# A change to a kernel

A Trainium2 kernel in Tile for eight cores. Each change is traced through the code before it is run; then its result is given, and at the end why.

## The inputs

From the reference program:

~~~python
D_MODEL = 1024
BATCH = 1
SEQ = 512
DEPTH = 2
GRID_W = 64
CTX_LEN = 256
HG_WIDTH = D_MODEL // 2
HG_HEADS = HG_WIDTH // 128
HG_DK = HG_WIDTH // HG_HEADS
HG_DV = HG_DK
ML_WIDTH = D_MODEL - HG_WIDTH
ML_HEADS = 4
ML_DK = ML_WIDTH // ML_HEADS // 2
ML_DV = ML_WIDTH // ML_HEADS
ML_CONV = 3
MIX_WIDTH = HG_WIDTH + ML_WIDTH
PROJ_DIM = 5 * HG_WIDTH + 2 * ML_HEADS * ML_DK + 2 * ML_WIDTH + 4 * ML_HEADS
CHUNK = 64
D_FF = 2816
N_EXPERTS = 8
TOP_K = 2
D_EXPERT = D_FF // TOP_K
DEEPNORM_ALPHA = (2 * DEPTH) ** 0.25
DEEPNORM_BETA = (8 * DEPTH) ** -0.25
LN_EPS = 1e-5
RMS_EPS = 1e-6
kernel_name = "hgrn2_mlstm_hybrid_dit_moe"
_drawn_inputs = setup_float32
def setup_float32(seed: int = 0) -> dict:
    key = jax.random.key(0)
    ks = jax.random.split(key, 24)
    nrm = jax.random.normal
    f32 = jnp.float32
    n_dense = (DEPTH + 1) // 2
    n_moe = DEPTH // 2
    d_in = D_MODEL ** -0.5
    ig_b = 0.1 * nrm(ks[10], (DEPTH, 2, 1, ML_HEADS), f32)
    fg_b = jnp.linspace(3.0, 6.0, ML_HEADS, dtype=f32) + 0.1 * nrm(ks[11], (DEPTH, 2, 1, ML_HEADS), f32)
    return {
        "x": nrm(ks[0], (BATCH, SEQ, D_MODEL), f32),
        "c": nrm(ks[1], (BATCH, D_MODEL), f32),
        "ctx": nrm(ks[2], (BATCH, CTX_LEN, D_MODEL), f32),
        "c_ctx": nrm(ks[3], (D_MODEL,), f32),
        "w_ada": 0.5 * d_in * nrm(ks[4], (DEPTH, D_MODEL, 6 * D_MODEL), f32),
        "b_ada": 0.02 * nrm(ks[5], (DEPTH, 6 * D_MODEL), f32),
        "w_in": d_in * nrm(ks[6], (DEPTH, D_MODEL, PROJ_DIM), f32),
        "ml_conv_w": (ML_CONV ** -0.5) * nrm(ks[7], (DEPTH, ML_CONV, 2 * ML_HEADS * ML_DK), f32),
        "ml_conv_b": 0.02 * nrm(ks[8], (DEPTH, 2 * ML_HEADS * ML_DK), f32),
        "hg_lower_bound": 0.1 * nrm(ks[9], (DEPTH, 2, HG_WIDTH), f32),
        "ml_gate_bias": jnp.concatenate([ig_b, fg_b], axis=2),
        "hg_norm": 1.0 + 0.05 * nrm(ks[12], (DEPTH, HG_HEADS, HG_DV), f32),
        "ml_norm": 1.0 + 0.05 * nrm(ks[13], (DEPTH, ML_HEADS, ML_DV), f32),
        "w_out": DEEPNORM_BETA * (MIX_WIDTH ** -0.5) * nrm(ks[14], (DEPTH, MIX_WIDTH, D_MODEL), f32),
        "ln_g": 1.0 + 0.05 * nrm(ks[15], (DEPTH, 2, D_MODEL), f32),
        "ln_b": 0.02 * nrm(ks[16], (DEPTH, 2, D_MODEL), f32),
        "ffn_w_gate_up": d_in * nrm(ks[17], (n_dense, D_MODEL, 2 * D_FF), f32),
        "ffn_w_down": DEEPNORM_BETA * (D_FF ** -0.5) * nrm(ks[18], (n_dense, D_FF, D_MODEL), f32),
        "router_w": d_in * nrm(ks[19], (n_moe, D_MODEL, N_EXPERTS), f32),
        "router_b": 0.01 * nrm(ks[20], (n_moe, N_EXPERTS), f32),
        "moe_w_gate_up": d_in * nrm(ks[21], (n_moe, N_EXPERTS, D_MODEL, 2 * D_EXPERT), f32),
        "moe_w_down": DEEPNORM_BETA * (D_EXPERT ** -0.5) * nrm(ks[22], (n_moe, N_EXPERTS, D_EXPERT, D_MODEL), f32),
    }
def setup_float32(seed=0):
    import zlib
    import numpy as np
    out = dict(_drawn_inputs(seed))
    spreads = {}
    factors = {'ctx': 6.237,
     'c_ctx': 4.363,
     'b_ada': 4.366,
     'ml_conv_b': 8.0,
     'hg_lower_bound': 23.779,
     'hg_norm': 8.0,
     'ml_norm': 8.0,
     'router_b': 47.431}
    for name, (base, spread) in spreads.items():
        noise = np.random.default_rng([zlib.crc32(name.encode()), seed]).standard_normal(out[name].shape)
        drawn = base * np.exp(spread * noise) if base else spread * noise
        out[name] = __import__('jax').numpy.asarray(drawn.astype(out[name].dtype))
    for name, factor in factors.items():
        out[name] = (out[name] * factor).astype(out[name].dtype)
    return out
def setup_inputs():
    return {k: jnp.asarray(v).astype(jnp.bfloat16) for k, v in setup_float32(0).items()}
~~~

## The kernel

This version passes the check below. Parts that the changes do not touch are left out, as marked.

~~~python
import contextlib
import ml_dtypes
import numpy as np
import concourse.bass as bass
import concourse.tile as tile
from concourse import mybir
F32 = mybir.dt.float32
BF = mybir.dt.bfloat16
U8 = mybir.dt.uint8
ALU = mybir.AluOpType
AF = mybir.ActivationFunctionType
RG = [list(range(8))]
ALPHA = 4.0 ** 0.25
LN_EPS = 1e-5
RMS_EPS = 1e-6
T = 768
LN32 = float(np.log(32.0))
MASKED = (1, 2, 4, 8)
SCAN = (
    """
ms K K2 f F pp:1 O z q c:0 qu:1 qk:1 ku:2 proj:2:0 w:0 l0:0 l0:1 qu:2 mg:0 ku:3
proj:2:1:0 qk:2 w:1 cv:0
lm:1 proj:2:1:1 qu:3 w:2 mg:1 ku:4
lm:2 p:0 qk:3 qu:4 mg:2 cm:0 v:0 cv:1 ku:5 O2:0
lm:3 p:5 c:1 qk:4 qu:5 mg:3 v:1 cs:0 vc:0 cm:1 ku:6 O2:1
lm:4 p:1 qk:5 qu:6 c:4 mg:4 v:2 vc:1 cs:1 ku:7
# ... lines 27 to 33 stand in the diff
proj:2:1:0 qk:2 w:1 cv:0
lm:1 proj:2:1:1 qu:3 w:2 mg:1 ku:4
lm:2 p:0 qk:3 qu:4 mg:2 cm:0 v:0 cv:1 ku:5
lm:3 p:5 c:1 qk:4 qu:5 mg:3 v:1 cs:0 vc:0 cm:1 ku:6
lm:4 p:1 qk:5 qu:6 c:4 mg:4 v:2 vc:1 cs:1 ku:7
# ... lines 39 to 45 stand in the diff
    mybir.EngineType.PE,
    mybir.EngineType.Activation,
    mybir.EngineType.DVE,
    mybir.EngineType.Pool,
    mybir.EngineType.SP,
}
DIRECT = (16, 32, 64)
def input_shard_spec():
    return {
        "w_ada": (None, None, ("core_a", "core_b", "hbm")),
        "b_ada": (None, ("core_a", "core_b", "hbm")),
        "hg_lower_bound": (None, "hbm", ("core_a", "core_b")),
        "ml_gate_bias": (None, "hbm", None, ("core_a", "core_b")),
        "moe_w_gate_up": (None, ("core_a", "core_b", "hbm"), None, None),
        "moe_w_down": (None, ("core_a", "core_b", "hbm"), None, None),
    }
def _consts(nc):
    eye = np.eye(128, dtype=np.float32)
    own = np.zeros((128, 128), np.float32)
    part = 0
    for nts in ((0, 1), (2, 3, 4, 5)):
        for ab in range(2):
            for nt in nts:
                for q in range(8):
                    own[part, 16 * nt + 8 * ab + (7 - q if ab else q)] = 1.0
# ... lines 71 to 108 left out
def kernel(tc, ins, outs):
# ... lines 110 to 119 left out
    with es:
        P1 = es.enter_context(tc.tile_pool(name="consts", bufs=1))
        W = es.enter_context(tc.tile_pool(name="weights", bufs=1))
        FW = es.enter_context(tc.tile_pool(name="ffnw", bufs=7))
# ... lines 124 to 129 left out
        V, S, G, TE, SP = nc.vector, nc.scalar, nc.gpsimd, nc.tensor, nc.sync
        def mm(out, lhsT, rhs, start, stop, **kw):
            TE.matmul(out=out, lhsT=lhsT, rhs=rhs, start=start, stop=stop, **kw)
        def gate(dst, src):
            G.tensor_copy(dst, src)
# ... lines 135 to 137 left out
        def busy(n, w, p=None):
            p = lv("busy") if p is None else p
            for _ in range(n):
# ... lines 141 to 145 left out
        def chunk(name):
            return FW.tile([128, 6144], BF, name=name, tag="ch")
        vrA = P1.tile([28, 128], BF, name="vrA")
        SP.dma_start(out=vrA[8:16, :], in_=ins["c_ctx"][:].rearrange("(k p) -> k p", p=128))
        S.dma_start(out=vrA[0:8, :], in_=ins["c"][0].rearrange("(k p) -> k p", p=128))
        fx = P1.tile([128, 2, 128], BF, name="fx")
        SP.dma_start(out=fx[:], in_=c_fixed[:, :, :])
        S.dma_start(out=vrA[16:28, :], in_=ins["b_ada"][:, :].rearrange("l (k p) -> (l k) p", p=128))
        wada = [chunk("wada0")]
        wsrc = ins["w_ada"][0].rearrange("(k p) n -> p k n", p=128)
        wdst = wada[0][:].rearrange("p (k n) -> p k n", k=8)
        SP.dma_start(out=wdst, in_=wsrc)
        xt = A.tile([128, 6, 1024], BF, name="xt", tag="xt")
        SP.dma_start(out=xt[:, 0:2, :], in_=ins["ctx"][0].rearrange("(t p) f -> p t f", p=128))
        SP.dma_start(out=xt[:, 2:6, :], in_=ins["x"][0].rearrange("(t p) f -> p t f", p=128))
# ... lines 161 to 179 left out
        def load_a(l, after=None):
            w = ins["w_in"][l].rearrange("(k p) n -> p k n", p=128)
            wA = W.tile([128, 8, 3, 128], BF, name=f"wA{l}", tag="wA")
            wV = W.tile([128, 8, 258], BF, name=f"wV{l}", tag="wV")
            gate(wA[0:1, 0, 0, 0:1], after)
            SP.dma_start(out=wA[:, :, 0, :], in_=w[:, :, bass.ds(512 + 512 * d + 128 * h, 128)])
            return wA, wV
        def load_b(l, wA, wV, after=None):
            w = ins["w_in"][l].rearrange("(k p) n -> p k n", p=128)
            if after is not None:
                gate(wA[0:1, 0, 1, 0:1], after)
            SP.dma_start(out=wA[:, :, 1, :], in_=w[:, :, bass.ds(128 * h, 128)])
            for g in range(2):
                SP.dma_start(
                    out=wV[:, :, 256 + g : 257 + g],
                    in_=w[:, :, bass.ds(3584 + 8 * d + h + 4 * g, 1)],
                    allow_slow_non_contiguous=True,
                )
            SP.dma_start(out=wA[:, :, 2, 0:64], in_=w[:, :, bass.ds(2560 + 64 * h, 64)])
            SP.dma_start(out=wA[:, :, 2, 64:128], in_=w[:, :, bass.ds(2816 + 64 * h, 64)])
            SP.dma_start(out=wV[:, :, 0:128], in_=w[:, :, bass.ds(1536 + 128 * h, 128)])
            SP.dma_start(out=wV[:, :, 128:256], in_=w[:, :, bass.ds(3072 + 128 * h, 128)])
        def load_g(l, after=None):
            w = ins["w_in"][l].rearrange("(k p) n -> p k n", p=128)
            wG = W.tile([128, 8, 2, 512], BF, name=f"wG{l}", tag="wG")
            if after is not None:
                gate(wG[0:1, 0, 0, 0:1], after)
            SP.dma_start(out=wG[:, :, 0, :], in_=w[:, :, 2048:2560])
# ... lines 208 to 217 stand in the diff
        def load_ffn(c, after=None):
            ch = chunk("ffc")
            if after is not None:
                gate(ch[0:1, 0:1], after)
            gu = ch[:, 0:4096].rearrange("p (k g n) -> p k g n", k=8, g=2)
            wd = ch[:, 4096:6144].rearrange("p (k n) -> p k n", k=2)
            SP.dma_start(out=gu[:, :, 0, :], in_=fsrc[:, :, 256 * c : 256 * c + 256])
            SP.dma_start(out=gu[:, :, 1, :], in_=fsrc[:, :, 2816 + 256 * c : 3072 + 256 * c])
            SP.dma_start(out=wd, in_=dsrc[:, 2 * c : 2 * c + 2, :])
            return gu, wd
        onesf = P1.tile([128, 128], F32, name="onesf")
        G.memset(onesf[:], 1.0)
        epsc = P1.tile([128, 2], F32, name="epsc")
        V.memset(epsc[:, 0:1], LN_EPS)
        V.memset(epsc[:, 1:2], RMS_EPS)
        def warm(func, src):
            dm = A.tile([1, 1], F32, name="dm", tag="dm", bufs=4)
            S.activation(dm[:], src, func, bias=epsc[0:1, 0:1], scale=0.0)
        warm(AF.Tanh, epsc[0:1, 0:1])
        vcA = P1.tile([128, 28], F32, name="vcA")
        pva = ps("pva")
        mm(pva[:, 0:28], vrA[:], idb[0:28, 0:28], True, True)
        V.tensor_copy(vcA[:], pva[:, 0:28])
        sg = P1.tile([128, 16], F32, name="sg")
        S.activation(sg[:], pva[:, 0:16], AF.Tanh, scale=0.5)
# ... lines 243 to 274 left out
        with tc.collective(replica_groups=RG, shared_outs=[malls[0][:]], sems=1) as cc:
            (recv,) = cc.sems
            inc = cc.remote_dma_broadcast_einops(malls[0][:], mrow0[:], remote_sem=recv, repeat="R p f -> S p R f")
            lwa = load_a(0, mrow0[0:1, 0:1])
            cc.wait_inc(recv, inc, acquire=[malls[0][:]])
        cf = P1.tile([128, 385], F32, name="cf")
        G.dma_start(out=cf[:], in_=c_f32[:, :])
        idf, upper, negm = cf[:, 0:128], cf[:, 128:256], cf[:, 256:384]
        mk = P1.tile([128, 6, 128], U8, name="mk")
        G.dma_start(out=mk[:], in_=c_mask[:, :, :])
        load_b(0, *lwa, malls[0][0:1, 0, 0:1])
        xo = A.tile([96, 1024], BF, name="xo", tag="xo")
        row = 0
        for name, nt in (("ctx", 2), ("x", 4)):
            for off in (8 * pid, (7 - pid) * 8 + 64):
                G.dma_start(
                    out=xo[row : row + 8 * nt, :],
                    in_=ins[name][0].rearrange("(t r) f -> t r f", t=nt)[:, bass.ds(off, 8), :],
                )
                row += 8 * nt
        wG = load_g(0)
        selt = P1.tile([128, 8], F32, name="selt")
        rb = P1.tile([128, 8], BF, name="rb")
        rw = P1.tile([128, 8, 8], BF, name="rw")
        wada.append(chunk("wada1"))
        SP.dma_start(
            out=wada[1][:].rearrange("p (k n) -> p k n", k=8), in_=ins["w_ada"][1].rearrange("(k p) n -> p k n", p=128)
        )
# ... lines 303 to 308 stand in the diff
        def mbc(l, c, m, k0, k1, n):
            return modc[l][:, c, 8 * m + k0 : 8 * m + k1].unsqueeze(2).to_broadcast([128, k1 - k0, n])
        hT = A.tile([128, 8, T], BF, name="hT", tag="hT")
        mods_recv(0)
        gbf = P1.tile([128, 2, 2], F32, name="gbf")
        vc = P1.tile([128, 90], F32, name="vc")
        rwf = P1.tile([128, 8, 8], F32, name="rwf")
        upb = P1.tile([128, 128], BF, name="upb")
        oml1 = P1.tile([128, 1], F32, name="oml1")
        kfc = P1.tile([128, 2, 4], F32, name="kfc")
        for x, v in enumerate((-0.25, 0.25, 0.5, 0.5)):
            V.memset(kfc[:, 0, x : x + 1], v)
        hnorm = P1.tile([128, 16], F32, name="hnorm")
        tapc = P1.tile([128, 2, 3], F32, name="tapc")
        tapt = P1.tile([128, 2, 3], F32, name="tapt")
        def column_consts():
            pvc = lv("pvc")
            mm(pvc[:, 0:90], vrB[:], idb[0:90, 0:90], True, True)
            V.tensor_copy(vc[:], pvc[:, 0:90])
            V.tensor_copy(gbf[:], gb[:])
            V.tensor_sub(oml1[:], vc[:, 80:81], vc[:, 81:82])
        def tap_consts():
            for l in range(2):
                c0, c2 = vc[:, 82 + 3 * l : 83 + 3 * l], vc[:, 84 + 3 * l : 85 + 3 * l]
                for o, x, y in ((0, c0, c2), (2, c2, c0)):
                    G.tensor_scalar_mul(tapc[:, l, o : o + 1], x, ds2[:, 0:1])
                    G.tensor_scalar(tapt[:, l, o : o + 1], y, ds2[:, 1:2], tapc[:, l, o : o + 1], ALU.mult, ALU.add)
                G.tensor_copy(tapt[:, l, 1:2], vc[:, 83 + 3 * l : 84 + 3 * l])
            G.tensor_sub(su6[:], upper[0:6, 0:6], idf[0:6, 0:6])
        su6 = P1.tile([6, 6], F32, name="su6")
        def late_consts():
# ... lines 340 to 345 left out
            G.tensor_scalar_mul(hnorm[:], vc[:, 64:80], 0.5)
# ... lines 347 to 349 left out
        def own_tokens():
            for half in range(2):
                pxo = ps("pxo")
                for k in range(4):
                    mm(pxo[:, 96 * k : 96 * k + 96], xo[:, 512 * half + 128 * k : 512 * half + 128 * k + 128], ownp[0:96, 0:96], True, True)
                V.tensor_copy(xrt[:, 4 * half : 4 * half + 4, :], pxo[:, 0:384].rearrange("p (k t) -> p k t", k=4))
# ... lines 356 to 365 left out
        def lncol(l, i):
            o = (l * 2 + i) * 8
            return vc[:, o : o + 8], vc[:, 32 + o : 40 + o]
# ... lines 369 to 380 left out
        def layer_norm(xr, pv, l, m, i, nctx, ntok):
# ... lines 382 to 385 left out
            for half in range(2):
                k0, k1 = 4 * half, 4 * half + 4
                if nctx:
                    V.tensor_tensor(u[:, k0:k1, 0:nctx], pv[half][:, :, 0:nctx], mbc(l, 1, m, k0, k1, nctx), ALU.mult)
                V.tensor_tensor(
                    u[:, k0:k1, nctx:ntok], pv[half][:, :, nctx:ntok], mbc(l, 0, m, k0, k1, ntok - nctx), ALU.mult
# ... lines 392 to 396 left out
            for half in range(2):
                for c, src in ((0, ub), (1, us)):
                    for k in range(4 * half, 4 * half + 4):
                        mm(
                            pst[:, 128 * c : 128 * c + ntok],
                            onesb[:],
                            src[:, k, 0:ntok],
# ... lines 404 to 414 left out
            S.activation(t0, t0, AF.Sqrt, bias=epsc[:, 0:1])
            if (l, i) != (1, 1):
                warm(AF.Tanh, t0[0:1, 0:1])
# ... lines 418 to 462 left out
        xg = None
        for l in range(2):
            wA, wV = lwa
# ... lines 466 to 478 left out
            def turn(k, part):
                a, b = ((0, 2), (2, 6))[part]
                p = ph[k, part] = (ps if part else lv)("ph")
                for lt in range(a, b):
                    nat = pick(lt, 1 - lt if lt < 2 else 7 - lt)
                    src, f0 = (xg[k // 4], 128 * (k % 4)) if l else (xt, 128 * k)
                    lh = src[:, bass.ds(nat, 1), f0 : f0 + 128].rearrange("p o f -> p (o f)")
# ... lines 486 to 496 left out
            def first_proj(k):
                for i in range(2):
                    mm(sh["p", 0, i][:, 0:384], wA[:, k, 0, :], hT[:, k, 384 * i : 384 * i + 384], k == 0, k == 7)
# ... lines 500 to 535 left out
            gt = A.tile([128, 8, 96], F32, name="gt", tag="gt")
            snd = A.tile([128, 8, 2 * ntok], BF, name="snd", tag="snd")
            otok = A.tile([128, 6, 128], BF, name="otok", tag="otok")
            stb = A.tile([128, 5, 128], BF, name="stb", tag="stb")
            sts = [A.tile([128, 128], F32, name=f"st{x}", tag=f"st{x}") for x in range(2)]
            sv = snd[:].rearrange("p s (y t a q) -> p s y t a q", y=2, t=nto, a=2)
# ... lines 542 to 552 left out
            def proj(j, i, part=None):
# ... lines 554 to 557 left out
                for k in range(8) if part is None else range(4 * part, 4 * part + 4):
                    mm(p[:, 0 : b - a], wA[:, k, j, :], hT[:, k, a:b], k == 0, k == 7)
            def proj_both(j):
                for i in range(2):
                    sh["p", j, i] = ps("pj")
                for k in range(8):
                    for i in range(2):
                        a, b = seg(i)
                        mm(sh["p", j, i][:, 0 : b - a], wA[:, k, j, :], hT[:, k, a:b], k == 0, k == 7)
# ... lines 567 to 596 left out
            def halves(t, hh, half, start):
                return t[:, start:T].rearrange("p (b two e) -> p b two e", two=2, e=hh)[:, :, half, :]
# ... lines 599 to 617 left out
            def kstep(x):
# ... lines 619 to 621 left out
                kv = halves(Kf, hh, 0, 0)
                G.tensor_tensor(kv, kv, fv[:, :, 1].unsqueeze(2).to_broadcast([128, nb, hh]), ALU.mult)
# ... lines 624 to 633 left out
            def first_mm(g):
                if g == 0:
                    sh["pl", 0] = [lv("pl") for _ in GO]
# ... lines 637 to 643 left out
            def levelmm(x):
# ... lines 645 to 647 left out
                if not direct or hh == DIRECT[0]:
                    sh["pl", x] = [lv("pl") for _ in GO]
# ... lines 650 to 672 left out
            def gates_mm():
                pgz = ps("pgz")
                for lt in range(6):
                    for k in range(8):
                        mm(pgz[:, 2 * lt : 2 * lt + 2], hT[:, k, 128 * lt : 128 * lt + 128], wV[:, k, 256:258], k == 0, k == 7)
# ... lines 678 to 795 left out
            def vals(lt):
                pv = sh["pv", lt] = ps("pv")
                for k in range(8):
                    mm(pv[:, 0:256], hT[:, k, 128 * lt : 128 * lt + 128], wV[:, k, 0:256], k == 0, k == 7)
# ... lines 800 to 809 left out
            def kv(x):
# ... lines 811 to 816 left out
            def stt(lt):
                st = sts[lt % 2]
                if lt == 0:
                    V.tensor_copy(st[:], sh["ds", 0])
                else:
                    V.scalar_tensor_tensor(
                        st[:], sts[1 - lt % 2][:], sh["ft"][7][:, lt : lt + 1], sh["ds", lt], ALU.mult, ALU.add
                    )
                G.tensor_copy(stb[:, lt, :], st[:])
# ... lines 826 to 856 left out
            def att_s(j):
                i0 = max(j, lt0) * 128
                wdt = T - i0
                off = sum(m.shape[-1] for m, _ in mat)
# ... lines 861 to 893 left out
            def og(y, part):
# ... lines 895 to 897 left out
                for m in (2 * part, 2 * part + 1):
                    for k in range(8):
                        mm(pgv[:, m, :], wG[:, k, y, 128 * m : 128 * m + 128], ho[:, k, 0:ntok], k == 0, k == 7)
            def og_act(y):
                pgv = sh["pg", y][:, 0:384].rearrange("p (m t) -> p m t", m=4)[:, :, 0:ntok]
                gv = gt[:, 4 * y : 4 * y + 4, 0:ntok]
# ... lines 904 to 908 left out
                else:
                    V.scalar_tensor_tensor(gv, gv, 1.0, nb_, ALU.add, ALU.mult)
            def mods1():
                if l == 0:
                    sh["mrow1"] = mods_send(1)
            def own():
                if l == 0:
                    own_tokens()
            def own2(c):
                if l == 0:
                    own_mod(c)
            def consts():
                if l == 0:
                    column_consts()
            def taps():
                if l == 0:
                    tap_consts()
                for x in range(3):
                    G.tensor_scalar_mul(dg[:, x, :], idb, tapt[:, l, x : x + 1])
            def consts2():
                if l == 0:
                    late_consts()
                    fold(0, 0, 0, 3, 4)
            ops = dict(
                proj=proj, f=feat_f, q=feat_q, F=fprod, qu=qupd, qk=qcst, ku=kstep, lm=levelmm, mg=merge, z=gates_mm, ms=clear, c=chain, p=chain_mm, K=consts, K2=taps, K3=consts2, l0=first_mm, qc=qcast, Z=idle, O2=own2, w=logsig, pp=proj_both, mr=maskrow, cv=conv, cm=conv_mm, cs=conv_silu,
# ... lines 934 to 956 stand in the diff
            for y in range(2):
                for a in range(2):
                    eng = V
                    for s, e in ((0, 2), (2, 6)) if l == 0 else ((0, 4),):
                        eng.tensor_tensor(
                            yv[:, y, :, s:e, a, :], rv[:, :, 0, y, s:e, a, :], rv[:, :, 1, y, s:e, 1 - a, :][:, :, ::-1, :], ALU.add
                        )
            ysq = A.tile([128, 8, 96], BF, name="ysq", tag="otok")
            prc = ps("prc")
            for y in range(2):
                m0, m1 = 4 * y, 4 * y + 4
                S.activation(ysq[:, m0:m1, 0:ntok], y32[:, m0:m1, 0:ntok], AF.Square)
                for m in range(m0, m1):
                    mm(prc[0:ntok, m : m + 1], ysq[:, m, 0:ntok], onesb[:, 0:1], True, True)
            yg = A.tile([128, 8, 96], F32, name="yg", tag="t3b")
            for y in range(2):
                m0, m1 = 4 * y, 4 * y + 4
                V.tensor_tensor(yg[:, m0:m1, 0:ntok], y32[:, m0:m1, 0:ntok], gt[:, m0:m1, 0:ntok], ALU.mult)
            busy(2, 512)
            rsc = A.tile([96, 8], F32, name="rsc", tag="rsc")
            rsh = A.tile([96, 2, 8], BF, name="rsh", tag="rsh")
            S.activation(rsc[0:ntok, :], prc[0:ntok, 0:8], AF.Sqrt, bias=epsc[0:ntok, 1:2], scale=1.0 / 128)
            V.reciprocal(rsc[0:ntok, :], rsc[0:ntok, :])
            V.tensor_copy(rsh[0:ntok, 0, :], rsc[0:ntok, :])
            V.tensor_tensor(rsh[0:ntok, 1, :], rsc[0:ntok, :], rsh[0:ntok, 0, :], ALU.subtract)
            yb = A.tile([128, 8, 96], BF, name="yb", tag="at")
            for y in range(2):
                m0, m1 = 4 * y, 4 * y + 4
                pr = ps("pr")
                prv = pr[:, 0:384].rearrange("p (m t) -> p m t", m=4)[:, :, 0:ntok]
                for m in range(4):
                    for x in range(2):
                        mm(
                            prv[:, m, :],
                            rsh[0:ntok, x, m0 + m : m0 + m + 1].to_broadcast([ntok, 128]),
                            idb[0:ntok, 0:ntok],
                            x == 0,
                            x == 1,
                        )
                V.tensor_tensor(yb[:, m0:m1, 0:ntok], yg[:, m0:m1, 0:ntok], prv, ALU.mult)
            pxs = [ps("px") for _ in range(2)]
            pxv = [p[:, 0:384].rearrange("p (m t) -> p m t", m=4) for p in pxs]
            for mh in range(2):
                for kh in range(2):
                    for m in range(4 * mh, 4 * mh + 4):
# ... lines 1002 to 1008 stand in the diff
                                skip_group_check=True,
                            )
            nt = layer_norm(xres, pxv, l, 2, 0, nctx, ntok)
            if l == 0:
                h2 = modulated(nt, 0, 0, nctx, ntok, BF, "ho")
                pfo = [ps("pfo") for _ in range(2)]
                pfv = [p[:, 0:384].rearrange("p (m t) -> p m t", m=4) for p in pfo]
                acts = {}
                def up(c):
                    gu, _ = ffn[c]
                    pgu = lv("pgu")
                    pguv = pgu[:, 0:384].rearrange("p (g m t) -> p g m t", g=2, m=2)
                    for g in range(2):
                        for m in range(2):
                            for k in range(8):
                                mm(pguv[:, g, m, :], gu[:, k, g, 128 * m : 128 * m + 128], h2[:, k, :], k == 0, k == 7)
                    sl = A.tile([128, 2, 96], F32, name="sl", tag="sl", bufs=2)
                    S.activation(sl[:], pguv[:, 0], AF.Tanh, scale=0.5)
                    ac2 = A.tile([128, 2, 96], BF, name="ac2", tag="ac2", bufs=2)
                    V.scalar_tensor_tensor(sl[:], sl[:], 1.0, pguv[:, 0], ALU.add, ALU.mult)
                    V.scalar_tensor_tensor(ac2[:], sl[:], 0.5, pguv[:, 1], ALU.mult, ALU.mult)
                    acts[c] = ac2
                def down(c):
                    _, wd = ffn[c]
# ... lines 1033 to 1046 left out
                for c in range(1, 11):
                    up(c)
                    down(c - 1)
                    if c == 1:
                        mown1 = sh["mrow1"]
                        with tc.collective(replica_groups=RG, shared_outs=[malls[1][:]], sems=1) as cc:
                            (recv,) = cc.sems
                            inc = cc.remote_dma_broadcast_einops(
                                malls[1][:], mown1[:], remote_sem=recv, repeat="R p f -> S p R f"
                            )
                            cc.wait_inc(recv, inc, acquire=[malls[1][:]])
# ... lines 1058 to 1061 left out
                warm(AF.Sqrt, acts[10][0:1, 0, 0:1])
                down(10)
                xg = [
                    A.tile([128, 6, 512], BF, name="xg0", tag="xt"),
                    FW.tile([128, 6, 512], BF, name="xg1", tag="ch"),
                ]
                xsend = A.tile([96, 1024], BF, name="xsend", tag="xo")
                with tc.collective(replica_groups=RG, shared_outs=[x_[:] for x_ in xg], sems=2) as cc:
# ... lines 1070 to 1072 left out
                    for half in range(2):
                        fs = slice(512 * half, 512 * half + 512)
                        ptk = ps("ptk")
                        for k in range(4):
                            mm(ptk[0:96, 128 * k : 128 * k + 128], hb[:, 4 * half + k, :], idb, True, True)
                        (vcopy if half else scopy)(xsend[:, fs], ptk[0:96, :])
                        incs.append(
                            cc.remote_dma_broadcast_einops(
                                xg[half][:],
                                xsend[:, fs],
                                remote_sem=cc.sems[half],
                                repeat="R (t p) f -> S (R p) t f",
                                sizes={"t": 6, "p": 16},
                            )
                        )
                    for half in range(2):
                        cc.wait_inc(cc.sems[half], incs[half], acquire=[xg[half][:]])
                x2 = affine(nt, 0, 1, ntok)
                ho = hb[:, :, 32:96]
                xres = x2[:, :, 32:96]
                wG = load_g(1, xg[1][0:1, 0, 0:1])
                moe = []
                msrc = ins["moe_w_gate_up"][0, 0].rearrange("(k p) n -> p k n", p=128)
                mdsrc = ins["moe_w_down"][0, 0].rearrange("(k p) n -> p k n", p=128)
                def load_moe(c, after=None):
                    wdt = 256 if c < 5 else 128
                    ch = chunk("moc")
                    if after is not None:
                        gate(ch[0:1, 0:1], after)
                    gu = ch[:, 0:4096].rearrange("p (k g n) -> p k g n", k=8, g=2)
                    wd = ch[:, 4096:6144].rearrange("p (k n) -> p k n", k=2)
                    SP.dma_start(out=gu[:, :, 0, 0:wdt], in_=msrc[:, :, 256 * c : 256 * c + wdt])
# ... lines 1105 to 1112 stand in the diff
                x1 = affine(nt, 1, 0, 64)
                h4b = A.tile([128, 8, 64], BF, name="h4b", tag="ho")
                V.tensor_copy(h4b[:], h4[:, :, 0:64])
                plg = ps("plg")
                for k in range(8):
                    mm(plg[0:64, 0:8], h4[:, k, 0:64], rwf[:, k, :], k == 0, k == 7)
                hsend = A.tile([64, 1024], BF, name="hsend", tag="xo")
                for half in range(2):
                    ptk = ps("ptkm")
                    for k in range(4):
                        mm(ptk[0:64, 128 * k : 128 * k + 128], h4b[:, 4 * half + k, :], idb, True, True)
                    if half == 0:
                        scopy(hsend[:, 0:512], ptk[0:64, :])
                busy(10, 512)
                lg = A.tile([64, 8], F32, name="lg", tag="lg")
                V.tensor_tensor(lg[:], plg[0:64, 0:8], rb[0:64, :], ALU.add)
                t8 = A.tile([64, 8], F32, name="t8", tag="t8")
                V.max(t8[:], lg[:])
                nsum = A.tile([64, 1], F32, name="nsum", tag="nsum")
                V.scalar_tensor_tensor(nsum[:], t8[:, 0:1], -1.0, t8[:, 1:2], ALU.mult, ALU.subtract)
                V.tensor_scalar_mul(nsum[:], nsum[:], 0.5)
                vcopy(hsend[:, 512:1024], ptk[0:64, :])
                cb_ = A.tile([64, 8], F32, name="cb_", tag="cb_")
                iota = A.tile([128, 512], F32, name="iota", tag="mdt")
                G.iota(iota[:], pattern=[[1, 512]], base=1, channel_multiplier=0, allow_small_or_imprecise_dtypes=True)
# ... lines 1138 to 1142 left out
                hs = big[:, 4096:6144].rearrange("p (k n) -> p k n", k=8)
                big2 = A.tile([128, 6144], BF, name="acty", tag="xt")
                actm = big2[:, 0:2816].rearrange("p (m n) -> p m n", m=11)
                ysl = big2[:, 2816:4864].rearrange("p (s f) -> p s f", s=2)
                cg = A.tile([128, 4, 8], F32, name="cg", tag="cg")
                with tc.collective(replica_groups=RG, shared_outs=[hg_, cg[:]], sems=2) as cc:
                    r0, r1 = cc.sems
                    pat = dict(repeat="R (t p) f -> S (R p) t f", sizes={"t": 4, "p": 16})
                    i0 = cc.remote_dma_broadcast_einops(hg_[:, :, 0:512], hsend[:, 0:512], remote_sem=r0, **pat)
                    i1 = cc.remote_dma_broadcast_einops(cg[:], cb_[:], remote_sem=r1, **pat)
                    i0 += cc.remote_dma_broadcast_einops(hg_[:, :, 512:1024], hsend[:, 512:1024], remote_sem=r0, **pat)
                    cc.wait_inc(r1, i1, acquire=[cg[:]])
                    cc.wait_inc(r0, i0, acquire=[hg_])
                V.tensor_tensor(cg[:], cg[:], selt[:].unsqueeze(1).to_broadcast([128, 4, 8]), ALU.mult)
                wt = A.tile([128, 4, 4], F32, name="wt", tag="wt")
                wtk, slot = wt[:, 0, :], wt[:, 2, :]
                V.tensor_reduce(wtk, cg[:], mybir.AxisListType.X, ALU.add)
                mskb = A.tile([128, 4], BF, name="mskb", tag="mskb")
                V.tensor_single_scalar(mskb[:], wtk, 0.0, ALU.is_gt)
                psl = ps("psl")
                mm(psl[:, 0:4], upb[:], mskb[:], True, False, skip_group_check=True)
                for t in range(3):
                    mm(psl[:, t + 1 : 4], onesb[:], mskb[:, t : t + 1].to_broadcast([128, 3 - t]), False, t == 2, skip_group_check=True)
                for t in range(4):
                    mm(psl[:, 4:5], onesb[:], mskb[:, t : t + 1], False, t == 3, skip_group_check=True)
                busy(3, 512)
# ... lines 1169 to 1175 stand in the diff
                    oh = A.tile([128, 4, ns], BF, name="oh", tag="et", bufs=2)
                    for t in range(4):
                        V.tensor_scalar(oh[:, t, :], iota[:, s0 : s0 + ns], slot[:, t : t + 1], 1.0, ALU.is_equal, ALU.mult)
                    if s0 == 0:
                        V.tensor_copy(whl[:, 0, :], wtk)
                        V.tensor_tensor(whl[:, 1, :], wtk, whl[:, 0, :], ALU.subtract)
                    for kk in range(4):
                        pg = lv("pgh")
                        for k in (2 * kk, 2 * kk + 1):
                            o = ns * (k % 2)
                            for t in range(4):
                                mm(pg[:, o : o + ns], hg_[:, t, 128 * k : 128 * k + 128], oh[:, t, :], t == 0, t == 3)
                        (scopy if kk % 2 else vcopy)(
                            hs[:, 2 * kk : 2 * kk + 2, 0:ns], pg[:, 0 : 2 * ns].rearrange("p (k n) -> p k n", k=2)
                        )
                    pds_ = {}
                    def eup(m):
                        gu, _ = moe[m // 2]
                        c0 = 128 * (m % 2)
                        pg = lv("pgm")
                        for g in range(2):
                            for k in range(8):
                                mm(pg[:, ns * g : ns * g + ns], gu[:, k, g, c0 : c0 + 128], hs[:, k, 0:ns], k == 0, k == 7)
                        sl = A.tile([128, 256], F32, name="slm", tag="sq", bufs=2)
                        S.activation(sl[:, 0:ns], pg[:, 0:ns], AF.Tanh, scale=0.5)
                        V.scalar_tensor_tensor(sl[:, 0:ns], sl[:, 0:ns], 1.0, pg[:, 0:ns], ALU.add, ALU.mult)
                        V.scalar_tensor_tensor(actm[:, m, 0:ns], sl[:, 0:ns], 0.5, pg[:, ns : 2 * ns], ALU.mult, ALU.mult)
                    def edown(m):
                        _, wd = moe[m // 2]
                        for st in range(nst):
                            for f in range(2):
                                if m == 0:
                                    pds_[st, f] = ps("pdn")
                                mm(
                                    pds_[st, f][:],
                                    actm[:, m, 128 * st : 128 * st + 128],
# ... lines 1212 to 1218 left out
                    for st in range(nst):
                        for t in range(4):
                            for x in range(2):
                                mm(
                                    pw[:, st : st + 1],
                                    oh[:, t, 128 * st : 128 * st + 128],
                                    whl[:, x, t : t + 1],
                                    t == 0 and x == 0,
                                    t == 3 and x == 1,
                                )
                    wsl = A.tile([128, 2], F32, name="wsl", tag="wsl")
                    V.tensor_copy(wsl[:, 0:nst], pw[:, 0:nst])
                    for st in range(nst):
                        pt = ps("pot")
                        for t in range(4):
                            mm(pt[:, 128 * t : 128 * t + 128], oh[:, t, 128 * st : 128 * st + 128], idb, True, True)
                        scopy(oht[:, st, :], pt[:])
                    for m in range(1, 11):
                        eup(m)
                        edown(m - 1)
                    edown(10)
                    for st in range(nst):
                        S.activation(ysl[:, st, 0:512], pds_[st, 0][:], AF.Copy, scale=wsl[:, st : st + 1])
                        V.tensor_scalar_mul(ysl[:, st, 512:1024], pds_[st, 1][:], wsl[:, st : st + 1])
                    for f in range(8):
                        pd = lv("pso")
                        for st in range(nst):
                            mm(pd[:], ysl[:, st, 128 * f : 128 * f + 128], oht[:, st, :], st == 0, st == nst - 1)
                        pdv = pd[:].rearrange("p (t r q) -> p r t q", t=4, r=8)
                        mv = moh[f // 4][:, :, f % 4, :].rearrange("p r (t q) -> p r t q", t=4)
                        if s0 == 0:
                            (scopy if f % 2 else vcopy)(mv, pdv)
# ... lines 1251 to 1261 stand in the diff
                        moe_block(256, 128)
                        with tc.If(nsel > 384):
# ... lines 1264 to 1271 stand in the diff
                        for x in range(2)
# ... lines 1273 to 1279 stand in the diff
                    x1[:],
                    [pvs[:, 256 * x : 256 * x + 256].rearrange("p (k t) -> p k t", k=4) for x in range(2)],
                    1, 5, 1, 0, 64,
                )
                g, b = lncol(1, 1)
                xb = A.tile([128, 8, 64], BF, name="xb", tag="ho")
                ntv = nt[:, :, 0:64].rearrange("p k (t a q) -> p k a t q", a=2, q=8)
                xsend = A.tile([64, 1024], BF, name="xsendf", tag="xo")
                xf = A.tile([128, 4, 1024], BF, name="xf", tag="xt")
                halves_ = [slice(0, 512), slice(512, 1024)]
                with tc.collective(replica_groups=RG, shared_outs=[xf[:]], sems=2) as cc:
                    incs = []
                    for half in range(2):
                        ptk = ps("ptkf")
                        k0, k1 = 4 * half, 4 * half + 4
                        nv = nt[:, k0:k1, 0:64]
                        V.tensor_tensor(nv, nv, g[:, k0:k1].unsqueeze(2).to_broadcast([128, 4, 64]), ALU.mult)
                        for a in range(2):
                            nva = ntv[:, k0:k1, a, :, ::-1] if a else ntv[:, k0:k1, a]
                            V.tensor_tensor(
                                xb[:, k0:k1, 32 * a : 32 * a + 32].rearrange("p k (t q) -> p k t q", q=8),
                                nva,
                                b[:, k0:k1].unsqueeze(2).unsqueeze(3).to_broadcast([128, 4, 4, 8]),
                                ALU.add,
                            )
                        for k in range(4 * half, 4 * half + 4):
                            mm(ptk[0:64, 128 * (k % 4) : 128 * (k % 4) + 128], xb[:, k, :], idb, True, True)
                        fs = halves_[half]
                        (vcopy if half else scopy)(xsend[:, fs], ptk[0:64, :])
                        inc = 0
                        for a in range(2):
                            inc += cc.remote_dma_broadcast_einops(
                                xf[64 * a : 64 * a + 64, :, fs],
                                xsend[32 * a : 32 * a + 32, fs],
                                remote_sem=cc.sems[half],
# ... lines 1315 to 1317 left out
                        incs.append(inc)
                    ov = out[0].rearrange("(t p) f -> p t f", p=128)
                    for half in range(2):
                        fs = halves_[half]
                        cc.wait_inc(cc.sems[half], incs[half], acquire=[xf[:, :, fs]])
                        SP.dma_start(out=ov[0:64, :, fs], in_=xf[0:64, :, fs])
                        for r, eng in enumerate((S, G, SP, S, G, SP, S, G)):
# ... lines 1325 to 1327 left out
~~~

## The check

Each version is built for the chip and then run in the instruction-level simulator with its race detector on. The run must end, and the outputs must be finite and agree with the reference within bounds. A version can fail by a data race, a semaphore race, a deadlock, NaN or inf, wrong values, a read of memory that it has not written, or a refusal by the build. The simulator fills memory that was never written with NaN and refuses most reads of bytes that still belong to an earlier tile. Tile gives a tile its slot at its first write; tiles of one tag take their slots in the order in which the code first writes them, while other ready work may be reordered; a deadlock over slots is found when the kernel is built. The race detector takes semaphore waits and drains, with what follows from them, as order. Queue order serves between TensorE's matmuls and transposes, except in the row-tile case below; on another engine it does not order a compute instruction's write after an earlier compute instruction's read, whatever the distance. It also counts as data races, when nothing orders them, two engines on one PSUM bank and 32-partition quadrant, reads included; two matmuls from different row tiles of one tiling mode into one bank and quadrant; and two Pool instructions in which different Q7 cores both read or both write the same 16 partitions, the cores being counted from each operand's start partition. A wait on an engine's compute instruction covers its earlier compute instructions. Most reads of SBUF or PSUM bytes last written under another tensor's name are refused, padding included.

## Change 1, to the kernel above

~~~diff
--- before.py
+++ after.py
@@ -27,7 +27,7 @@
 lm:5 c:2 qk:6 qu:7 v:3 p:2 vc:2 k:0 ku:8
 lm:6 c:3 qk:7 qu:8 k:1 v:4 vc:3 kc:0 mr:0 kc:1
 lm:7 mr:1 e:0 s:0 v:5 vc:4 e:1 kt:0 kt:1 s:1 mg:5
-vc:5 kv:0 kv:1 qc e:2 g:0:0 s:2 st:0 st:1 e:3 hi:0 hi:1 st:2 s:3 e:4 g:0:1 st:3 s:4 o:0 e:5 st:4 g:1:0 s:5 hs:0 hs:1 n:0 o:1 hx:0 x:0 hx:1 n:1 x:1 g:1:1 M Z K3 ga:0 ga:1
+vc:5 kv:0 kv:1 qc e:2 s:2 st:0 st:1 e:3 hi:0 hi:1 st:2 s:3 e:4 st:3 s:4 o:0 e:5 st:4 s:5 hs:0 hs:1 n:0 o:1 hx:0 x:0 hx:1 n:1 x:1
 """,
     """
 ms K2 f F pp:1 z q c:0 qu:1 qk:1 ku:2 proj:2:0 w:0 l0:0 l0:1 qu:2 mg:0 ku:3
@@ -39,7 +39,7 @@
 lm:5 c:2 qk:6 qu:7 v:3 p:2 vc:2 k:0 ku:8
 lm:6 c:3 qk:7 qu:8 k:1 v:4 vc:3 kc:0 mr:0 kc:1
 lm:7 mr:1 e:0 s:0 v:5 vc:4 e:1 kt:0 kt:1 s:1 mg:5
-vc:5 kv:0 kv:1 qc e:2 g:0:0 s:2 st:0 st:1 e:3 hi:0 hi:1 st:2 s:3 e:4 g:0:1 st:3 s:4 o:0 e:5 st:4 g:1:0 s:5 hs:0 hs:1 n:0 o:1 hx:0 x:0 hx:1 n:1 x:1 g:1:1 M Z K3 ga:0 ga:1
+vc:5 kv:0 kv:1 qc e:2 s:2 st:0 st:1 e:3 hi:0 hi:1 st:2 s:3 e:4 st:3 s:4 o:0 e:5 st:4 s:5 hs:0 hs:1 n:0 o:1 hx:0 x:0 hx:1 n:1 x:1
 """,
 )
 ORDERED = {
@@ -208,10 +208,10 @@
             SP.dma_start(out=wG[:, :, 1, :], in_=w[:, :, 3600:4112])
             return wG
         def load_o(l):
-            wO = W.tile([128, 8, 1024], BF, name=f"wO{l}", tag="wG")
+            wO = [chunk("woc")[:, 0:4096].rearrange("p (k n) -> p k n", k=4) for _ in range(2)]
             src = ins["w_out"][l].rearrange("(k p) n -> p k n", p=128)
             for half in range(2):
-                SP.dma_start(out=wO[:, 4 * half : 4 * half + 4, :], in_=src[:, 4 * half : 4 * half + 4, :])
+                SP.dma_start(out=wO[half], in_=src[:, 4 * half : 4 * half + 4, :])
             return wO
         fsrc = ins["ffn_w_gate_up"][0].rearrange("(k p) n -> p k n", p=128)
         dsrc = ins["ffn_w_down"][0].rearrange("(k p) n -> p k n", p=128)
@@ -303,6 +303,7 @@
         SP.dma_start(out=selt[:], in_=c_sel[bass.ds(pid, 1), :, :].rearrange("o e f -> (o e) f"))
         SP.dma_start(out=rb[:], in_=ins["router_b"][0].partition_broadcast(128))
         SP.dma_start(out=rw[:], in_=ins["router_w"][0].rearrange("(k p) e -> p k e", p=128))
+        wO = load_o(0)
         ffn = [load_ffn(c) for c in range(3)]
         def mcol(l, c, m, k):
             return modc[l][:, c, 8 * m + k : 8 * m + k + 1]
@@ -934,23 +935,26 @@
                 k=kshift, kc=kshift_copy, v=vals, vc=vals_copy, kt=kt, kv=kv, st=stt, hi=hg_in, hs=hg_state, hx=hg_ship,
                 e=att_e, s=att_s, o=att_o, n=att_n, x=att_ship, g=og, ga=og_act, M=mods1, O=own,
             )
-            for step in SCAN[l].split():
-                name, *args = step.split(":")
-                ops[name](*(int(x) for x in args))
-            warm(AF.Sqrt, snd[0:1, 0, 0:1])
-            wO = load_o(l)
+            def run(steps):
+                for step in steps.split():
+                    name, *args = step.split(":")
+                    ops[name](*(int(x) for x in args))
+            run(SCAN[l])
             rcv = A.tile([128, 8, 2 * ntok], BF, name="rcv", tag="et", bufs=2)
             with tc.collective(replica_groups=RG, shared_outs=[rcv[:]], sems=1) as cc:
                 (recv,) = cc.sems
                 inc = cc.remote_dma_broadcast_einops(rcv[:], snd[:], remote_sem=recv, rearrange="R p S f -> S p R f")
+                run("K3 g:0:0 g:0:1 ga:0 g:1:0 g:1:1 ga:1 M")
                 cc.wait_inc(recv, inc, acquire=[rcv[:]])
             g1 = rcv[0:1, 0, 0:1]
             if l == 0:
                 ffn += [load_ffn(c, g1) for c in range(3, 6)]
                 ffn += [load_ffn(c) for c in range(6, 11)]
             else:
-                load_moe(4, g1)
+                load_moe(3, g1)
+                load_moe(4)
                 load_moe(5)
+            warm(AF.Sqrt, gt[0:1, 7, 0:1])
             y32 = A.tile([128, 8, 96], F32, name="y32", tag="t3c")
             rv = rcv[:].rearrange("p (h d) (y t a q) -> p h d y t a q", d=2, y=2, t=nto, a=2)
             yv = y32[:, :, 0:ntok].rearrange("p (y h) (t a q) -> p y h t a q", y=2, a=2, q=8)
@@ -1002,7 +1006,7 @@
                         for k in range(4 * kh, 4 * kh + 4):
                             mm(
                                 pxv[m // 4][:, m % 4, 0:ntok],
-                                wO[:, k, 128 * m : 128 * m + 128],
+                                wO[kh][:, k - 4 * kh, 128 * m : 128 * m + 128],
                                 yb[:, k, 0:ntok],
                                 k == 0 and m % 4 == 0,
                                 k == 7,
@@ -1105,8 +1109,8 @@
                     SP.dma_start(out=gu[:, :, 1, 0:wdt], in_=msrc[:, :, 1408 + 256 * c : 1408 + 256 * c + wdt])
                     SP.dma_start(out=wd[:, 0 : wdt // 128, :], in_=mdsrc[:, 2 * c : 2 * c + wdt // 128, :])
                     moe.append((gu, wd))
-                load_moe(0, xg[1][0:1, 0, 0:1])
-                for c in range(1, 4):
+                wO = load_o(1)
+                for c in range(3):
                     load_moe(c)
             else:
                 h4 = modulated(nt, 1, 0, 0, 64, F32, "gt")
@@ -1169,7 +1173,11 @@
                 V.tensor_tensor(slot, psl[:, 0:4], mskb[:], ALU.mult)
                 cnt = A.tile([1, 1], mybir.dt.int32, name="cnt", tag="cnt")
                 V.tensor_copy(cnt[:], psl[0:1, 4:5])
-                moh = [W.tile([128, 8, 4, 64], BF, name="mo", tag=t_) for t_ in ("wG", "wA")]
+                wide = W.tile([128, 2, 2048], BF, name="mo0", tag="wG")
+                moh = [
+                    wide[:, 0, :].rearrange("p (r k t) -> p r k t", r=8, k=4),
+                    W.tile([128, 8, 4, 64], BF, name="mo1", tag="wA")[:],
+                ]
                 whl = A.tile([128, 2, 4], BF, name="whl", tag="whl")
                 def moe_block(s0, ns):
                     nst = ns // 128
@@ -1251,11 +1259,11 @@
                         else:
                             V.tensor_tensor(mv, mv, pdv, ALU.add)
                 rsv = [
-                    W.tile([128, 8, 256], BF, name="rsv0", tag="wV"),
-                    FW.tile([128, 8, 256], BF, name="rsv1", tag="ch"),
+                    W.tile([128, 8, 256], BF, name="rsv0", tag="wV")[:],
+                    wide[:, 1, :].rearrange("p (r f) -> p r f", r=8),
                 ]
                 pvs = ps("pvs")
-                with tc.collective(replica_groups=RG, shared_outs=[r_[:] for r_ in rsv], sems=2) as cc:
+                with tc.collective(replica_groups=RG, shared_outs=rsv, sems=2) as cc:
                     moe_block(0, 256)
                     nsel = nc.values_load(cnt[0:1, 0:1], min_val=0, max_val=512)
                     with tc.If(nsel > 256):
@@ -1264,8 +1272,8 @@
                             moe_block(384, 128)
                     inc = [
                         cc.remote_dma_broadcast_einops(
-                            rsv[x][:],
-                            moh[x][:].rearrange("p r k t -> p r (k t)"),
+                            rsv[x],
+                            moh[x].rearrange("p r k t -> p r (k t)"),
                             remote_sem=cc.sems[x],
                             rearrange="R p S f -> S p R f",
                         )
@@ -1273,7 +1281,7 @@
                     ]
                     warm(AF.Sqrt, moh[0][0:1, 0, 0, 0:1])
                     for x in range(2):
-                        cc.wait_inc(cc.sems[x], inc[x], acquire=[rsv[x][:]])
+                        cc.wait_inc(cc.sems[x], inc[x], acquire=[rsv[x]])
                         for r in range(8):
                             mm(pvs[:, 256 * x : 256 * x + 256], idb, rsv[x][:, r, :], r == 0 and x == 0, r == 7, skip_group_check=True)
                 nt = layer_norm(
~~~

### Trace

1. Hunks in order.
- `SCAN`: both final lines lose `g:0:0`, `g:0:1`, `g:1:0`, `g:1:1`, `M`, `Z`, `K3`, `ga:0`, `ga:1`.
- `load_o`: two chunks of tag "ch" instead of one tile of tag "wG".
- `wO = load_o(0)` before the first three `load_ffn`.
- Scan loop becomes `run`. The removed steps, less `Z`, run between the broadcast of `snd` and its wait. In layer 1 `load_moe(3, g1)` moves in. The Sqrt warm reads `gt`.
- Out projection indexes `wO[kh][:, k - 4 * kh, ...]`.
- End of layer 0: `load_o(1)`, then `load_moe` 0 to 2, without the gate.
- `moh[0]` and `rsv[1]` become halves of `wide`, tag "wG"; other uses drop `[:]`.

2. Are the removed steps all still run, with producers first? The new string is `K3 g:0:0 g:0:1 ga:0 g:1:0 g:1:1 ga:1 M`. `K3` writes `hnorm` through `late_consts`, and stands before `ga:0`. Part 0 precedes part 1 for each y, with m in (0,1) and then (2,3), so all four blocks of `sh["pg", y]` are filled before `og_act(y)`. `M` sets `sh["mrow1"]`, read as `mown1 = sh["mrow1"]` in the c == 1 trip, later. `Z` is `idle`; its body is left out, and no printed line reads a result of it. In layer 1 `M` and `K3` do nothing by `if l == 0`.

3. Can compute sit inside that collective? The first collective already holds `lwa = load_a(...)`, and the MoE one holds whole `moe_block` calls. `mods_send` is left out; its broadcast is printed separately at c == 1, so nothing printed nests a collective. The new work reads `ho`, `wG` and constants, among others, and writes PSUM and `gt`. No printed part of it writes `snd`, which the DMA is reading, or `rcv`, which peers write.

4. PSUM load: the two `pg` tiles became live in the last line of the scan, at `g:0:0` and at `g:1:0`, and stayed live across the attention tiles after them. Now `pg` 0 is filled and consumed by `ga:0` before `g:1:0` in code order. That holds fewer tiles at a time, and Tile supplies the waits between PE and the readers.

5. Slots of "ch", `bufs=7`. First-write order: wada0, wada1, woc, woc, ffc0, ffc1, ffc2. That is seven, all slots full. ffc3 needs wada0 back; its visible role is the layer 0 modulation, done early. ffc4 needs wada1 back, whose reader is `mods_send(1)` under `M`. `M` now stands before the loads and depends on none of them. ffc5 needs a woc slot, so it waits for the out projection.

6. Does that close a cycle? ffc5's first write is `gate(ch[0:1, 0:1], after)`, on Pool. If Pool stood there in strict order, would the out projection need a later Pool instruction? Between the loads and `pxs` the printed work is `eng = V` adds, V multiplies and a V subtract, `S.activation`, `V.reciprocal`, V copies and PE matmuls. `busy` is partly left out, but its arguments suggest filler matmuls. No Pool or SP instruction stands there. So `yb` is reached, the matmuls read `wO[0]` and `wO[1]`, and ffc5 and ffc6 get their slots. ffc7 to ffc10 then wait on ffc0 onward, which `up` and `down` free in ascending order; these loads are ungated and on SP. No cycle.

7. End of layer 0: xg1, woc, woc, moc0, moc1, moc2 make six live tiles once the ffc tiles are released by `down(10)`. For their slots the ungated loads need only those releases. Does dropping the gate uncover a race? The gate was a Pool write into a fresh chunk; the slot wait itself comes from Tile, and the DMA destinations are chunks other than xg1. Order is kept by the tile releases.

8. Layer 1: moc3 takes the seventh slot. moc4 needs xg1, last read by `turn` through `src, f0 = (xg[k // 4], ...)` in the scan's preparation and by a gate in layer 0. Both precede. moc5 needs a woc slot, released by layer 1's out projection, which again needs no SP load after it. `moe.append` runs for c = 0,1,2, then 3,4,5, so `moe[m // 2]` is right. The old `rsv1` claim is gone from "ch"; six moc tiles remain. Where `big` lives is left out; a seventh chunk would still fit.

9. `wO` arithmetic: each chunk's 0:4096 viewed as k = 4, n = 1024. Half 0 holds k 0 to 3, half 1 holds 4 to 7. kh = 1, k = 4 reads index 0; k = 7 reads index 3. Layer 1's `wO` is assigned after layer 0's last use, and nothing reassigns it before use. All 4096 read elements are written by its own DMA.

10. `wide`: 2 × 2048 bf16 = 8192 bytes, inside wG's 8 × 2 × 512 × 2 = 16384. Its predecessor in "wG" is now wG1, whose last readers are `g:1:*` of layer 1, long before. `moh[0]` covers bytes 0 to 4095, r × k × t = 8 × 4 × 64 = 2048 elements; `rsv[1]` covers 4096 to 8191, 8 × 256. Do peers' writes into `rsv[1]` collide with local writes of `moh[0]`? The bytes are disjoint. A shared output that is part of a locally written tile also appears as `hg_` beside `hs = big[:, 4096:6144]`.

11. May a peer write `rsv[1]` while wG1 is still read there? `shared_outs=rsv` names those bytes, so the receiver's readiness covers the slot, as for any shared output. The reads `rsv[x][:, r, :]` follow `cc.wait_inc(..., acquire=[rsv[x]])`, and all eight r blocks arrive, so no old wG1 bytes are read.

12. View shapes: `moh[f // 4][:, :, f % 4, :]` gives 128 × 8 × 64, as before. `moh[x].rearrange("p r k t -> p r (k t)")` is contiguous, 64 × 4 = 256, matching `rsv`. `moh[0][0:1, 0, 0, 0:1]` is written by f = 0 in block 0, outside the If. `moh[1]`, `rsv[0]` carry `[:]`, so all four are access patterns.

13. The warm reads `gt[0:1, 7, 0:1]`: written by `ga:1`, which covers m 4 to 7 and columns 0:ntok. With scale 0.0 and the eps bias, Sqrt gets a positive value if `gt` is finite. The Trainium skill's ScalarE page makes a table choice the compiler's job, so moving the warm changes time, not values.

14. Weighing: the riskiest new accesses are ffc5's gated claim of a woc slot and the `wide` tile shared with peers. The first is closed by the absence of Pool or SP work before the `wO[kh]` matmuls, the second by the split `wide[:, 0, :]` and `wide[:, 1, :]` with the acquire on `rsv[x]`. Remaining doubt lies in omitted bodies: `mods_send`, `late_consts`, other uses of "ch". The forecast is that the version will pass.

Verdict before the run: it passes the check (chance of passing: 80 in 100).

### Result

The version passed the check.

## Why change 1 passed

A near version read memory that it had not written, or went out of bounds:

~~~text
concourse.bass_interp.WorkerFailure: Worker process crashed during simulation: 1 (exit code 1), 2 (exit code 1), 3 (exit code 1), 4 (exit code 1), 5 (exit code 1), 6 (exit code 1), 7 (exit code 1), 8 (exit code 1)
Worker 1 raised RuntimeError: Attempt to read data for sbuf tensor hnorm_283 (id: 48) accessed memory that's uninitialized
(The other workers' errors are in this exception's `raised`, and on stderr.)
~~~

From that version to this one:

~~~diff
--- before.py
+++ after.py
@@ -28,5 +28,5 @@
 lm:6 c:3 qk:7 qu:8 k:1 v:4 vc:3 kc:0 mr:0 kc:1
 lm:7 mr:1 e:0 s:0 v:5 vc:4 e:1 kt:0 kt:1 s:1 mg:5
-vc:5 kv:0 kv:1 qc e:2 s:2 st:0 st:1 e:3 hi:0 hi:1 st:2 s:3 e:4 st:3 s:4 o:0 e:5 st:4 s:5 hs:0 hs:1 n:0 o:1 hx:0 x:0 hx:1 n:1 x:1 g:0:0 g:0:1 ga:0 g:1:0 g:1:1 ga:1 M K3
+vc:5 kv:0 kv:1 qc e:2 s:2 st:0 st:1 e:3 hi:0 hi:1 st:2 s:3 e:4 st:3 s:4 o:0 e:5 st:4 s:5 hs:0 hs:1 n:0 o:1 hx:0 x:0 hx:1 n:1 x:1
 """,
     """
@@ -40,5 +40,5 @@
 lm:6 c:3 qk:7 qu:8 k:1 v:4 vc:3 kc:0 mr:0 kc:1
 lm:7 mr:1 e:0 s:0 v:5 vc:4 e:1 kt:0 kt:1 s:1 mg:5
-vc:5 kv:0 kv:1 qc e:2 s:2 st:0 st:1 e:3 hi:0 hi:1 st:2 s:3 e:4 st:3 s:4 o:0 e:5 st:4 s:5 hs:0 hs:1 n:0 o:1 hx:0 x:0 hx:1 n:1 x:1 g:0:0 g:0:1 ga:0 g:1:0 g:1:1 ga:1 M K3
+vc:5 kv:0 kv:1 qc e:2 s:2 st:0 st:1 e:3 hi:0 hi:1 st:2 s:3 e:4 st:3 s:4 o:0 e:5 st:4 s:5 hs:0 hs:1 n:0 o:1 hx:0 x:0 hx:1 n:1 x:1
 """,
 )
@@ -936,11 +936,14 @@
                 e=att_e, s=att_s, o=att_o, n=att_n, x=att_ship, g=og, ga=og_act, M=mods1, O=own,
             )
-            for step in SCAN[l].split():
-                name, *args = step.split(":")
-                ops[name](*(int(x) for x in args))
+            def run(steps):
+                for step in steps.split():
+                    name, *args = step.split(":")
+                    ops[name](*(int(x) for x in args))
+            run(SCAN[l])
             rcv = A.tile([128, 8, 2 * ntok], BF, name="rcv", tag="et", bufs=2)
             with tc.collective(replica_groups=RG, shared_outs=[rcv[:]], sems=1) as cc:
                 (recv,) = cc.sems
                 inc = cc.remote_dma_broadcast_einops(rcv[:], snd[:], remote_sem=recv, rearrange="R p S f -> S p R f")
+                run("K3 g:0:0 g:0:1 ga:0 g:1:0 g:1:1 ga:1 M")
                 cc.wait_inc(recv, inc, acquire=[rcv[:]])
             g1 = rcv[0:1, 0, 0:1]
~~~

The order of `K3` against `ga:0` could most easily have broken. `late_consts` holds the printed write `G.tensor_scalar_mul(hnorm[:], vc[:, 64:80], 0.5)`, and `consts2` runs it only for `l == 0`. The gating in `og_act` presumably reads `hnorm` (its operand lines are left out). Tile takes dependencies from the order in which the code writes accesses, so a read written before the first write has nothing to wait for.

The line that keeps it right is `run("K3 g:0:0 g:0:1 ga:0 g:1:0 g:1:1 ga:1 M")`: `K3` stands first. The near version ended its scan with `ga:0 g:1:0 g:1:1 ga:1 M K3`, and its run stopped with a read of `hnorm_283` that is "uninitialized". The message names the tensor but not the reader; `ga:0` is the likely one. The first kernel had `K3 ga:0 ga:1`, the safe order. The rule comes from the message and the check's text: most reads of never-written memory are refused, as this one of `hnorm` was.

The second place is the move into the collective. `cc.wait_inc` by default executes nothing; this core's later accesses of `rcv` wait for the count, and the moved steps, which stand before it and in their printed parts do not touch `rcv`, are not held up by it. On "ch", `M` precedes the loads that need the slot of `wada1`, its likely reader.

On a chip. No chip run of this version is shown, and a pass in the simulator leaves that open.

The trace in hindsight. Step 2 decided it: "`K3` writes `hnorm` through `late_consts`, and stands before `ga:0`", the very order that the near version lacks. No conclusion of a step is found false, but step 3's list of writes ("writes PSUM and `gt`") is too short: `K3` also writes `hnorm`, as step 2 says. Recounted: seven chunks fill `bufs=7` before ffc3; `wide` is 8192 of 16384 bytes; each half is 2048 elements. Steps 5, 6 and 8 rest partly on left-out lines (`mods_send`, `busy`, `big`) and step 2 on the body of `idle`; the pass settles that those hide no fault the check sees. Step 10 leans on `hg_` and `big`, whose definitions are left out; its disjoint bytes close the point alone.

To carry over. When steps of a scheduled list are moved, check for each moved reader that the step which first writes its constants still stands before it in the code's order, especially where that writer runs only in the first layer.
